# A change to a kernel

A Trainium2 kernel in raw Bass. Each change is traced through the code before it is run; then its result is given, and at the end why.

## The inputs

From the reference program:

~~~python
D_MODEL = 1024
BATCH = 1
SEQ = 256
DEPTH = 2
MIX_WIDTH = D_MODEL
POOL_WIDTH = MIX_WIDTH // 2
POOL_WINDOWS = (2, 4, 8, 16)
N_POOL_GROUPS = len(POOL_WINDOWS)
POOL_GROUP = POOL_WIDTH // N_POOL_GROUPS
ATTN_WIDTH = MIX_WIDTH - POOL_WIDTH
HEAD_DIM = 64
N_HEADS = ATTN_WIDTH // HEAD_DIM
N_KV_HEADS = 2
GQA_GROUP = N_HEADS // N_KV_HEADS
WINDOW = 128
BLOCK = 128
Q_OFF = POOL_WIDTH
K_OFF = Q_OFF + N_HEADS * HEAD_DIM
V_OFF = K_OFF + N_KV_HEADS * HEAD_DIM
IN_WIDTH = V_OFF + N_KV_HEADS * HEAD_DIM
N_KEYS = 128
N_EXPERTS = N_KEYS * N_KEYS
PEER_HEADS = 8
PEER_TOPK = 16
D_KEY = 256
D_HALF = D_KEY // 2
PEER_CHUNK = 128
RMS_EPS = 1e-6
N_MOD = 6
GRID_W = 64
ROPE_THETA = 10000.0
EPS = 1e-6
NEG_INF = -1e30
Q_BLOCK = 128
MLA_HEADS = 4
MLA_Q_RANK = 192
MLA_KV_RANK = 128
MLA_NOPE_DIM = 64
MLA_ROPE_DIM = 32
MLA_V_DIM = 64
DIFF_HEADS = 4
DIFF_QK_DIM = 32
DIFF_V_DIM = 64
SWA_Q_HEADS = 4
SWA_KV_HEADS = 2
SWA_GROUP = SWA_Q_HEADS // SWA_KV_HEADS
SWA_HEAD_DIM = 64
def setup_inputs(seed=0):
    out = dict(first_inputs(seed))
    for name, value in second_inputs(seed + 1).items():
        if name != "x":
            out[name + "_2"] = value
    return out
def setup_inputs(seed=0):
    import zlib
    import numpy as np
    out = dict(_drawn_inputs(seed))
    spreads = {}
    factors = {'norm2_g': 3.08,
     'q_norm_g': 5.02,
     'k_norm_g': 4.904,
     'mla_q_norm_g_2': 6.429,
     'diff_lambda_q1_2': 3.85,
     'diff_lambda_k1_2': 4.184,
     'diff_lambda_q2_2': 5.688,
     'diff_lambda_k2_2': 8.0,
     'diff_subln_g_2': 2.725,
     'swa_sinks_2': 8.0,
     'attn_sinks': 5.49,
     'out_g_mla_2': 2.982}
    for name, (base, spread) in spreads.items():
        noise = np.random.default_rng([zlib.crc32(name.encode()), seed]).standard_normal(out[name].shape)
        drawn = base * np.exp(spread * noise) if base else spread * noise
        out[name] = __import__('jax').numpy.asarray(drawn.astype(out[name].dtype))
    for name, factor in factors.items():
        out[name] = (out[name] * factor).astype(out[name].dtype)
    return out
~~~

## The kernel

This version passes the check below. Parts that the changes do not touch are left out, as marked.

~~~python
import math
from contextlib import ExitStack
import numpy as np
import concourse.bass as bass
from concourse import mybir
F32 = mybir.dt.float32
I32 = mybir.dt.int32
U32 = mybir.dt.uint32
ALU = mybir.AluOpType
ACT = mybir.ActivationFunctionType
AX = mybir.AxisListType.X
L = 2
SLOTS = 11
SLOT = 2048
AHEAD = 2
WIDE = 4
BATCH = 1
LIGHT = "light"
STEPS = 50
SPARE = 3
OWN = 1
SKEW = 2
PACE = 0
PAR = 3720
TINY = -3.0e38
EPS = 1e-6
C_ID, C_ND, C_ROPE, C_IOTA, C_END = 0, 128, 640, 1024, 1040
C_SM = C_ND
P1 = dict(n1=(0, 1024), n2=(1024, 1024), ps=(2048, 512), qg=(2560, 64), kg=(2624, 64), sink=(2688, 8), mg=(2696, 1024))
P2 = dict(n1=(0, 1024), n2=(1024, 1024), q=(2048, 192), kv=(2240, 128), lam=(2368, 128), sub=(2496, 64), sink=(2560, 4),
          oa=(2564, 256), oc=(2820, 256), od=(3076, 256))
X_CQ, X_CKV, X_KR, X_BQ, X_BV, X_SQ, X_SK, X_SV, X_NQ, X_NK, X_NV = 0, 192, 320, 352, 864, 1120, 1376, 1504, 1632, 1888, 2144
class Token:
    def __init__(self, sem, value=None):
        self.sem, self.value, self.used = sem, value, False
class Engine:
    def __init__(self, sem, chained=False):
        self.sem, self.items, self.chained, self.last = sem, [], chained, None
    def __call__(self, waits, fn):
        tok = Token(self.sem)
        self.items.append((flat([waits, self.last]), fn, tok, None))
        if self.chained:
            self.last = tok
        return tok
    def dma(self, waits, fn, sem, value):
        tok = Token(sem, value)
        self.items.append((flat(waits), fn, None, sem))
        return tok
    def number(self):
        n = 0
        for _, _, tok, _ in self.items:
            if tok is not None and tok.used:
                n += 1
                tok.value = n
    def emit(self, eng):
        seen = {}
        for waits, fn, tok, sem in self.items:
            for w in waits:
                if seen.get(id(w.sem), 0) < w.value:
                    seen[id(w.sem)] = w.value
                    eng.wait_ge(w.sem, w.value)
            ins = fn(eng)
            if sem is not None:
                ins.then_inc(sem, 16)
            elif tok is not None and tok.used:
                ins.then_inc(tok.sem, 1)
def flat(waits):
    out = []
    for w in waits:
        if isinstance(w, (list, tuple)):
            out += flat(w)
        elif w is not None:
            w.used = True
            out.append(w)
    return out
def bc(ap, shape):
    return ap.to_broadcast(shape)
def build(nc, I, out):
    with ExitStack() as ctx:
        def sb(name, n, dt=F32):
            return ctx.enter_context(nc.sbuf_tensor(name, [128, n], dt))
        def sem(name):
            return ctx.enter_context(nc.semaphore(name))
        X = sb("X", 2048)[:, :].rearrange("p (t d) -> p t d", t=2)
        MOD = sb("MOD", 5120)[:, :]
        G2 = sb("G2", 2048)[:, :]
        PARB = sb("PARB", PAR)[:, :]
        HT = sb("HT", 2048)[:, :].rearrange("p (c s) -> p c s", c=8)
        H = sb("H", 2048)[:, :].rearrange("p (t d) -> p t d", t=2)
        PRJ = sb("PRJ", 2560)[:, :]
        QK = sb("QK", 6144)[:, :]
        CST = sb("CST", C_END)[:, :]
        ONES = sb("ONES", 128)[:, :]
        ACC = sb("ACC", 1024)[:, :].rearrange("p (b n) -> p b n", b=2)
        DG = sb("DG", 4 * 128)[:, :].rearrange("p (b n) -> p b n", b=4)
        CREP = DG[:, 0:3, :]
        SC = sb("SC", 512)[:, :]
        GATE = sb("GATE", 256)[:, :]
        AV = sb("AV", 256)[:, :]
        EID = sb("EID", 256, I32)[:, :]
        TV = sb("TV", 2 * 64)[:, :]
        TI = sb("TI", 2 * 64, U32)[:, :]
        TC = sb("TC", 256)[:, :]
        RNG = sb("RNG", SLOTS * SLOT)[:, :]
        PS = ctx.enter_context(nc.psum_tensor("PS", [128, 8, 512], F32))
        pe, act, dve, pool, sp = (Engine(sem("s_" + n), n in ("act", "dve")) for n in ("pe", "act", "dve", "pool", "sp"))
        ld = [sem(f"ld{u}") for u in range(SLOTS)]
        ga = [sem(f"ga{u}") for u in range(SLOTS)]
        s_par, s_mod, s_x, s_out = sem("s_par"), sem("s_mod"), sem("s_x"), sem("s_out")
        s_md, s_row = sem("s_md"), sem("s_row")
        ident = CST[:, C_ID:C_ID + 128]
        JVS = [QK[:, 5120:6144]]
        slots = dict(free=[(u, []) for u in range(SLOTS)], n={})
        class Item:
            def __init__(self):
                self.u, self.waits = slots["free"].pop(0)
                self.ap = RNG[:, self.u * SLOT:(self.u + 1) * SLOT]
            def count(self, sem):
                slots["n"][id(sem)] = slots["n"].get(id(sem), 0) + 16
                return sem, slots["n"][id(sem)]
            def release(self, *toks):
                slots["free"].append((self.u, list(toks)))
        def load(src, n):
            it = Item()
            dst = it.ap[:, 0:n]
            it.tok = sp.dma(it.waits, lambda e: e.dma_start(dst, src), *it.count(ld[it.u]))
            it.ap = dst
            return it
        def stream(srcs):
            todo, under = list(srcs), []
            while todo or under:
                while todo and len(under) < 1 + AHEAD:
                    under.append(load(*todo.pop(0)))
                yield under.pop(0)
        bank = dict(free=[[] for _ in range(8)], next=0, pair=0, pairs=(2,))
        def single():
            b = 4 + bank["next"] % 4
            bank["next"] += 1
            return b, bank["free"][b]
        turn = dict(n=0, sc=0)
        def evac(dst, src, waits, scale=1.0):
            turn["n"] += 1
            if turn["n"] % 2:
                return act(waits, lambda e: e.activation(dst, src, ACT.Copy, scale=scale))
            if scale == 1.0:
                return dve(waits, lambda e: e.tensor_copy(dst, src))
            return dve(waits, lambda e: e.tensor_scalar(dst, src, scale, None, ALU.mult))
        def scratch(n):
            if turn["sc"] % 512 + n > 512:
                turn["sc"] += 512 - turn["sc"] % 512
            c = turn["sc"] % 512
            turn["sc"] += n
            return SC[:, c:c + n]
        def tt(dst, a, b, op, waits):
            return dve(waits, lambda e: e.tensor_tensor(dst, a, b, op))
        def stt(dst, a, s, b, op0, op1, waits):
            return dve(waits, lambda e: e.scalar_tensor_tensor(out=dst, in0=a, scalar=s, in1=b, op0=op0, op1=op1))
        def ts(dst, a, s1, s2, op0, op1, waits):
            if op1 is None:
                return dve(waits, lambda e: e.tensor_scalar(dst, a, s1, None, op0))
            return dve(waits, lambda e: e.tensor_scalar(dst, a, s1, s2, op0, op1))
        def mm(dst, a, b, start, stop_, waits=()):
            return pe(waits, lambda e: e.matmul(dst, a, b, start=start, stop=stop_))
        t_cst = sp.dma([], lambda e: e.dma_start(CST, I["cst"]), s_x, 16)
        COND = scratch(24)
        t_c = sp.dma([t_cst], lambda e: e.dma_start(COND[:, 0:8], I["cT"]), s_x, 32)
        t_x = sp.dma([t_c], lambda e: e.dma_start(X, I["x"].rearrange("(t p) d -> p t d", p=128)), s_x, 48)
        EPSC = sb("EPSC", 1)[:, :]
        SKB = sb("SKB", 256)[:, :]
        BB = ACC.rearrange("p b n -> p (b n)")
        s_bb = sem("s_bb")
        s_sm = sem("s_sm")
        s_row2 = [sem("s_row0"), sem("s_row1")]
        s_sk = sem("s_sk")
        t_one = dve([], lambda e: e.memset(ONES, 1.0))
        t_eps = dve([], lambda e: e.memset(EPSC, EPS))
        k1 = act([t_c], lambda e: e.activation(COND[:, 8:16], COND[:, 0:8], ACT.Exp, scale=-1.0))
        k1 = ts(COND[:, 8:16], COND[:, 8:16], 1.0, None, ALU.add, None, [k1])
        k1 = dve([k1], lambda e: e.reciprocal(COND[:, 8:16], COND[:, 8:16]))
        t_cond = tt(COND[:, 16:24], COND[:, 0:8], COND[:, 8:16], ALU.mult, [k1])
        t_rep = None
        for k in range(3):
            src = COND[:, 21 + k:22 + k]
            dst = CREP[:, k, :]
            t_rep = dve([t_cond], lambda e, dst=dst, src=src: e.tensor_copy(dst, bc(src, [128, 128])))
        st = dict(x=[[t_x], [t_x]], par=[], mod=[], ht=[], h=[[], []], prj=[], qa=[], qb=[], grp=[[], []], acc=[[], []],
                  npar=0, nmod=0, row=[[], []], gi=0, dg=[[] for _ in range(4)], dn=0, tv=[[], []], tn=0)
        def load_par(src, n):
            st["npar"] += 16
            t = sp.dma(st["par"], lambda e: e.dma_start(PARB[:, 0:n], src.partition_broadcast(128)), s_par, st["npar"])
            st["par"] = []
            return t
        def ada(l):
            if l == 0:
                tb = sp.dma([], lambda e: e.dma_start(MOD, I["bada"][0][0:5120].partition_broadcast(128)), s_mod, 16)
                tb2 = sp.dma([tb], lambda e: e.dma_start(G2[:, 0:1024], I["bada"][0][5120:6144].partition_broadcast(128)),
                             s_mod, 32)
            else:
                tb2 = None
            ws = stream([(I["wada"][l * 24 + b], 2048) for b in range(24)])
            done = []
            for b in range(24):
                w = next(ws)
                wv = w.ap.rearrange("p (k n) -> p k n", k=8)
                a = ACC[:, b % 2, 0:256]
                t = ts(a, wv[:, 0, :], COND[:, 16:17], None, ALU.mult, None, [w.tok, t_cond, st["acc"][b % 2]])
                for k in range(1, 5):
                    t = stt(a, wv[:, k, :], COND[:, 16 + k:17 + k], a, ALU.mult, ALU.add, [t])
                yield
                bk, fr = single()
                for k in range(3):
                    mm(PS[:, bk, 0:256], CREP[:, k, :], wv[:, 5 + k, :], k == 0, False, [w.tok, t_rep, fr])
                p = mm(PS[:, bk, 0:256], ONES, a, False, True, [t, t_one])
                w.release(p, t)
                st["acc"][b % 2] = [p]
                yield
                if l == 0:
                    m = MOD[:, b * 256:(b + 1) * 256] if b < 20 else G2[:, (b - 20) * 256:(b - 19) * 256]
                    t = tt(m, PS[:, bk, 0:256], m, ALU.add, [p, tb2])
                else:
                    m = ACC[0:1, b % 2, 256:512]
                    t = act([p, st["row"][b % 2]], lambda e, m=m, bk=bk: e.activation(m, PS[0:1, bk, 0:256], ACT.Copy))
                    dr = I["modd"][0:1, b * 256:(b + 1) * 256]
                    d = sp.dma([t], lambda e, m=m, dr=dr: e.dma_start(dr, m), s_row2[b % 2], 16 * (b // 2 + 1))
                    st["row"][b % 2] = [d]
                bank["free"][bk] = [t]
            st["ada"] = [t] if l == 0 else st["row"][0] + st["row"][1]
        def rstd(srcs, D, waits):
            n = len(srcs)
# ... lines 230 to 255 left out
        def norm(g, b, waits):
            s, ts_ = rstd([X[:, 0, :], X[:, 1, :]], 1024.0, [st["x"][0], st["x"][1]])
            hs = []
            for t in range(2):
                k = stt(H[:, t, :], X[:, t, :], s[:, t:t + 1], g, ALU.mult, ALU.mult, [ts_, waits, st["h"][t]])
                if b is not None:
                    k = tt(H[:, t, :], H[:, t, :], b, ALU.add, [k])
                hs.append(k)
            toks, last = transpose_tm(H, HT, hs, st["ht"])
            st["ht"] = []
            st["h"] = [[last], [last]]
            return toks, hs
        def tokens_by(hT, w, width, t, k8, waits, fr, bk):
            wv = w.ap.rearrange("p (k n) -> p k n", k=k8)
            for k in range(k8):
                p = mm(PS[:, bk, 0:width], hT[:, k, t * 128:(t + 1) * 128], wv[:, k, :], k == 0, k == k8 - 1,
                       [w.tok, waits, fr])
            return p
        def residual(items, hT, waits):
            for j, w in enumerate(items):
                for t in range(2):
                    bk, fr = single()
                    p = tokens_by(hT, w, 256, t, 8, waits, fr, bk)
                    xs = X[:, t, j * 256:(j + 1) * 256]
                    v = tt(xs, PS[:, bk, 0:256], xs, ALU.add, [p, st["x"][t]])
                    bank["free"][bk] = [v]
                    st["x"][t] = [v]
                w.release(p)
            st["ht"] = [p]
# ... lines 285 to 297 left out
        def group(t, maps, keys, scale, waits, Y, ycol, res, bias=None, sink=None, lam=None):
            n, it = len(maps), Item()
            nk = keys // 128
            P = it.ap[:, 0:1024].rearrange("p (i k) -> p i k", i=4)[:, 0:n, 0:keys]
            PT = it.ap[:, 1024:2048]
# ... lines 303 to 309 left out
            src, ready, pfree = sc, p, it.waits
            if bias is not None:
                ready = bias(P, sc, [p, pfree])
                src, pfree = P, []
# ... lines 314 to 316 left out
            k = dve([ready], lambda e: e.reduce_max(mx, src, AX))
            if sink is not None:
                k = tt(mx, mx, sink, ALU.max, [k])
            k = ts(ng, mx, -scale, None, ALU.mult, None, [k])
            for i in range(n):
                a = act([k, pfree], lambda e, i=i: e.activation(P[:, i, :], src[:, i, :], ACT.Exp, bias=ng[:, i:i + 1],
                                                                scale=scale, accum_out=rs[:, i:i + 1]))
            if bias is None:
                bank["free"][b0] = bank["free"][b0 + 1] = [a]
            if sink is not None:
                k = tt(mx, sink, mx, ALU.subtract, [k])
                e1 = act([k], lambda e: e.activation(mx, mx, ACT.Exp))
            yield
            ls = a
            if sink is not None:
                ls = tt(rs, rs, mx, ALU.add, [e1, a])
            r = dve([ls], lambda e: e.reciprocal(rd, rs))
            no, PO = n, P
            if lam is not None:
                no = n // 2
                k = r
# ... lines 338 to 364 left out
            o = PS[:, bk, 0:no * 64]
            if lam is not None:
                v = dve([p, st["yfree"]], lambda e: e.tensor_copy(Y[:, t, ycol:ycol + no * 64], o))
            else:
# ... lines 369 to 372 left out
            res.append((v, p))
        def overlapped(gens, wide=2):
            live, todo = [], list(gens)
            while live or todo:
                if todo and len(live) < wide:
                    live.append(todo.pop(0))
                for g in list(live):
                    if next(g, 0) == 0:
                        live.remove(g)
                yield
        def advance(gen):
            for _ in range(3):
                if next(gen, None) is not LIGHT:
                    return
        def after(ready, gen):
            while not ready():
                yield
            yield from gen
        def run(gen):
            for _ in gen:
                pass
# ... lines 394 to 396 left out
        JS = QK[:, 2048:3072]
        JD = QK[:, 3072:4096]
        HALF = QK[:, 4096:4608].rearrange("p (b i s) -> p b i s", b=2, i=2)
        S = QK[:, 4608:5120].rearrange("p (b i s) -> p b i s", b=2, i=2)
        st.update(kt=[[], []], qt=[], pl=[], half=[[], []], s=[[], []], pj=[[], []], hfree=[[], []], htf=[[], []])
        st.update(eid=[[], []])
        def norm1t(t, g, b, waits):
            s, tr = rstd([X[:, t, :]], 1024.0, [st["x"][t]])
            yield
            k = stt(H[:, t, :], X[:, t, :], s[:, 0:1], g, ALU.mult, ALU.mult, [tr, waits, st["hfree"][t]])
            hs = tt(H[:, t, :], H[:, t, :], b, ALU.add, [k])
            yield
            yield from transposed(t, hs)
        def transposed(t, hs):
# ... lines 411 to 424 left out
            st["hready"], st["htready"] = hs, out
        def mix(l, t, tk):
            c = lambda k: PARB[:, P1[k][0]:P1[k][0] + P1[k][1]]
            sh1, sc1, g1, sh2, sc2 = (MOD[:, i * 1024:(i + 1) * 1024] for i in range(5))
            if t == 0:
# ... lines 430 to 432 left out
                if l > 0:
                    t1 = sp.dma([st["ada"], st["modf"]], lambda e: e.dma_start(
                        MOD, I["modd"][0, 0:5120].partition_broadcast(128)), s_md, 16)
                    t2 = sp.dma([t1], lambda e: e.dma_start(
                        G2[:, 1024:2048], I["modd"][0, 5120:6144].partition_broadcast(128)), s_md, 32)
                    t3 = t2
                    for a0 in range(0, 6144, 1024):
# ... lines 440 to 444 left out
                        yield
                    st["ada"] = st["bf"]
                m1 = stt(sc1, sc1, 1.0, c("n1"), ALU.add, ALU.mult, [st["ada"], tp])
                m2 = stt(sc2, sc2, 1.0, c("n2"), ALU.add, ALU.mult, [st["ada"], tp])
                st["m"] = [m1, m2, tp]
                st["tp"] = tp
# ... lines 451 to 511 left out
                def bias(P, sc, waits, hg=hg, nd=nd):
                    for i in range(4):
                        k = stt(P[:, i, :], nd[:, 0:(t + 1) * 128], 2.0 ** -(hg * 4 + i + 1), sc[:, i, :],
                                ALU.mult, ALU.add, waits)
                    return k
# ... lines 517 to 595 left out
        def vmax(dst, src, waits):
            return dve(waits, lambda e: e.max(dst, src))
        def vindex(dst, top, src, waits):
            return dve(waits, lambda e: e.max_index(dst, top, src))
        def vreplace(dst, top, src, waits):
            return dve(waits, lambda e: e.match_replace(dst, top, src, TINY))
        def topk(t, h, S, ready, tk):
# ... lines 603 to 633 left out
            JF = JS[:, 256:288]
# ... lines 635 to 650 left out
            tk.append((c6, g))
        st.update(h2=[[], []], gate=[[], []], ada=[], modf=[], bf=[])
        def experts(l, t, tk, own, behind):
            owed, done = 0.0, 0
# ... lines 655 to 671 left out
            for b in range(128 // BATCH):
# ... lines 673 to 690 left out
                pend.append((its, j1 + b * BATCH))
                if len(pend) > SKEW:
                    k, p, lt = finish(*pend.pop(0))
                if len(tk) < 8:
                    for _ in range(OWN):
                        advance(own)
                if len(tk) == 8:
                    run(own)
                if len(tk) == 8 and behind is not None:
                    owed += max(0.0, (STEPS - done) / max(1, 128 // BATCH - SPARE - b))
                    while owed >= 1:
                        owed -= 1
# ... lines 703 to 707 left out
            for hf in range(2):
                xs = X[:, t, hf * 512:(hf + 1) * 512]
                k2 = tt(JD[:, 0:512], PS[:, hf, :], g2[:, hf * 512:(hf + 1) * 512], ALU.mult, [p, st["ada"]])
                v = tt(xs, JD[:, 0:512], xs, ALU.add, [k2, st["x"][t]])
                bank["free"][hf] = [v]
# ... lines 713 to 716 left out
        def rope(dst, src, n, half, tab, tmp, waits):
            cc = tab[:, 0:2 * half].rearrange("p (a b) -> p a b", a=2)
            ss = tab[:, 2 * half:4 * half].rearrange("p (a b) -> p a b", a=2)
            for z in range(2):
                c = bc(cc[:, z, :].unsqueeze(1), [128, n, half])
                k = tt(dst[:, :, z, :], src[:, :, z, :], c, ALU.mult, waits)
                s = bc(ss[:, z, :].unsqueeze(1), [128, n, half])
                k = tt(tmp[:, :, z, :], src[:, :, 1 - z, :], s, ALU.mult, waits)
            for z in range(2):
                k = tt(dst[:, :, z, :], dst[:, :, z, :], tmp[:, :, z, :], ALU.add, [k])
            return k
        def block2(l, tp):
# ... lines 729 to 743 left out
            Y = H
            st["yfree"] = [st["h"][0], st["h"][1]]
            A = QK[:, 0:2048].rearrange("p (i s) -> p i s", i=8)
            B = QK[:, 2048:6144].rearrange("p (i s) -> p i s", i=16)
# ... lines 748 to 751 left out
                lk = c("lam")[:, z * 64 + 32:z * 64 + 64]
                k = dve([tp, st.get("jva", [])], lambda e, lq=lq, lk=lk, z=z: e.tensor_tensor_reduce(
                    out=JVS[0][:, 0:32], in0=lq, in1=lk, scale=1.0, scalar=0.0, op0=ALU.mult, op1=ALU.add,
                    accum_out=ls[:, z:z + 1]))
            st["jv"] = [k]
            k = act([k], lambda e: e.activation(ls[:, 2:4], ls[:, 0:2], ACT.Exp))
            tlam = stt(ls[:, 4:5], ls[:, 2:3], lam0, ls[:, 3:4], ALU.add, ALU.subtract, [k])
            lam = ls[:, 4:5]
            wu = load(I["wuq"][l], 768)
            ct = Item()
            wk = load(I["wukv"][l], 512)
            KVB = PRJ[:, 0:1024].rearrange("p (t n) -> p t n", t=2)
            QF = PRJ[:, 1024:1792].rearrange("p (t n) -> p t n", t=2)
            TMP = PRJ[:, 1792:2560]
            tmpf = st["prj"]
            kv_t, qd = [], []
            lastqk = []
            for t in range(2):
                s, tr = rstd([prj[:, t, X_CQ:X_CQ + 192]], 192.0, [[pj[t]]])
                k1 = stt(prj[:, t, X_CQ:X_CQ + 192], prj[:, t, X_CQ:X_CQ + 192], s[:, 0:1], c("q"), ALU.mult, ALU.mult,
                         [tr, tp])
                s2, tr2 = rstd([prj[:, t, X_CKV:X_CKV + 128]], 128.0, [[pj[t]]])
                k2 = stt(prj[:, t, X_CKV:X_CKV + 128], prj[:, t, X_CKV:X_CKV + 128], s2[:, 0:1], c("kv"), ALU.mult,
                         ALU.mult, [tr2, tp])
                bk, fr = single()
                for (dd, a) in ((PS[:, bk, 0:128], prj[:, t, 0:128]), (PS[0:64, bk, 128:256], prj[:, t, 128:192]),
                                (PS[:, bk, 256:384], prj[:, t, X_CKV:X_CKV + 128])):
                    p = pe([k1, k2, fr, t_cst], lambda e, dd=dd, a=a: e.transpose(dd, a, ident))
                CT = ct.ap[:, t * 384:(t + 1) * 384]
                v1 = act([p, ct.waits], lambda e, CT=CT, bk=bk: e.activation(CT[:, 0:128], PS[:, bk, 0:128], ACT.Copy))
                v2 = act([v1], lambda e, CT=CT, bk=bk: e.activation(CT[0:64, 128:256], PS[0:64, bk, 128:256], ACT.Copy))
                v3 = act([v2], lambda e, CT=CT, bk=bk: e.activation(CT[:, 256:384], PS[:, bk, 256:384], ACT.Copy))
                bank["free"][bk] = [v1, v2, v3]
                wuv = wu.ap.rearrange("p (k n) -> p k n", k=2)
                bk, fr = single()
                mm(PS[:, bk, 0:384], CT[:, 0:128], wuv[:, 0, :], True, False, [v1, v2, v3, wu.tok, fr])
                pq = mm(PS[:, bk, 0:384], CT[0:64, 128:256], wuv[0:64, 1, :], False, True)
                kq = dve([pq, tmpf], lambda e, t=t, bk=bk: e.tensor_copy(QF[:, t, :], PS[:, bk, 0:384]))
                bank["free"][bk] = [kq]
                bk, fr = single()
                pk = mm(PS[:, bk, :], CT[:, 256:384], wk.ap, True, True, [wk.tok, fr])
                kk_ = act([pk, tmpf], lambda e, t=t, bk=bk: e.activation(KVB[:, t, :], PS[:, bk, :], ACT.Copy))
                bank["free"][bk] = [kk_]
                tab = rp(t)[:, 0:64]
                qv = QF[:, t, :].rearrange("p (i d) -> p i d", i=4)
                RQ = TMP[:, 0:128].rearrange("p (i d) -> p i d", i=4)
                kr_ = rope(RQ.rearrange("p i (a b) -> p i a b", a=2), qv[:, :, 64:96].rearrange("p i (a b) -> p i a b", a=2),
                           4, 16, tab, TMP[:, 128:256].rearrange("p (i a b) -> p i a b", i=4, a=2), [kq, t_cst, lastqk])
                kq2 = dve([kr_], lambda e, qv=qv, RQ=RQ: e.tensor_copy(qv[:, :, 64:96], RQ))
                RK = TMP[:, 256:288]
                kr2 = rope(RK.rearrange("p (i a b) -> p i a b", i=1, a=2),
                           prj[:, t, X_KR:X_KR + 32].rearrange("p (i a b) -> p i a b", i=1, a=2), 1, 16, tab,
                           TMP[:, 288:320].rearrange("p (i a b) -> p i a b", i=1, a=2), [pj[t], t_cst])
                KF = TMP[:, 320:704].rearrange("p (i d) -> p i d", i=4)
                kf1 = dve([kk_], lambda e, t=t, KF=KF: e.tensor_copy(
                    KF[:, :, 0:64], KVB[:, t, 0:256].rearrange("p (i d) -> p i d", i=4)))
                kf2 = dve([kr2], lambda e, KF=KF, RK=RK: e.tensor_copy(KF[:, :, 64:96], bc(RK.unsqueeze(1), [128, 4, 32])))
                a1, _ = heads_T(A[:, 0:4, :], [qv[:, i, :] for i in range(4)], 96, t, [kq2], st["qa"])
                a2, p2 = heads_T(A[:, 4:8, :], [KF[:, i, :] for i in range(4)], 96, t, [kf1, kf2], st["qa"])
                lastqk = [p2]
                qd += a1 + a2
                kv_t.append(kk_)
            wu.release(pq)
            wk.release(pk)
            ct.release(pk)
            latent, diff, window, near = [], [], [], []
            gm = []
            for t in range(2):
                maps = [(A[0:96, i, t * 128:(t + 1) * 128], A[0:96, 4 + i, :],
                         lambda kc, i=i: KVB[:, kc, 256 + i * 64:256 + (i + 1) * 64]) for i in range(4)]
                gm.append(group(t, maps, 256, 96.0 ** -0.5, [qd, kv_t], Y, 0, latent))
            RB = PRJ[:, 1024:1536]
            RT = PRJ[:, 1536:2048]
            prev = p2
            qdd = []
            for t in range(2):
                v = prj[:, t, X_BQ:X_BQ + 512].rearrange("p (i a b) -> p i a b", i=16, a=2)
                k = rope(RB.rearrange("p (i a b) -> p i a b", i=16, a=2), v, 16, 16, rp(t)[:, 0:64],
                         RT.rearrange("p (i a b) -> p i a b", i=16, a=2), [pj[t], prev])
                a, prev = heads_T(B, [RB[:, i * 32:(i + 1) * 32] for i in range(16)], 32, t, [k], [st["qb"], st["plf"]])
                qdd += a
            gd = []
            for t in range(2):
                for hg in range(2):
                    maps = [(B[0:32, hg * 4 + i, t * 128:(t + 1) * 128], B[0:32, 8 + hg * 4 + i, :],
                             lambda kc, i=i, hg=hg: prj[:, kc, X_BV + (hg * 2 + i // 2) * 64:X_BV + (hg * 2 + i // 2 + 1) * 64])
                            for i in range(4)]
                    gd.append(group(t, maps, 256, 32.0 ** -0.5, [qdd, tlam], Y, 256 + hg * 128, diff, lam=lam))
            qs, qn = [], []
            def window_heads():
                pv = prev
                for t in range(2):
                    v = prj[:, t, X_SQ:X_SQ + 384].rearrange("p (i a b) -> p i a b", i=6, a=2)
                    k = rope(RB[:, 0:384].rearrange("p (i a b) -> p i a b", i=6, a=2), v, 6, 32, rp(t)[:, 64:192],
                             RT[:, 0:384].rearrange("p (i a b) -> p i a b", i=6, a=2), [pj[t], pv])
                    yield
                    fr = [w for _, w in latent]
                    a, pv = heads_T(A[:, 0:4, :], [RB[:, i * 64:(i + 1) * 64] for i in range(4)], 64, t, [k], fr, 0.125)
                    b, pv = heads_T(A[:, 4:6, :], [RB[:, i * 64:(i + 1) * 64] for i in range(4, 6)], 64, t, [k], fr)
                    qs.extend(a + b)
                st["prj"] = [pv]
            gw = []
            for t in range(2):
                sm = CST[:, C_SM + t * 256:C_SM + (t + 1) * 256]
                def bias(P, sc, waits, sm=sm):
                    return tt(P, sc, bc(sm.unsqueeze(1), [128, 4, 256]), ALU.add, [waits, st["smw"]])
                maps = [(A[0:64, i, t * 128:(t + 1) * 128], A[0:64, 4 + i // 2, :],
                         lambda kc, i=i: prj[:, kc, X_SV + (i // 2) * 64:X_SV + (i // 2 + 1) * 64]) for i in range(4)]
                gw.append(group(t, maps, 256, 1.0, qs, Y, 512, window, bias=bias, sink=c("sink")))
            def near_heads():
                fr = [w for _, w in diff]
                for t in range(2):
                    a, _ = heads_T(B[:, 0:4, :], [prj[:, t, X_NQ + i * 64:X_NQ + (i + 1) * 64] for i in range(4)], 64, t,
                                   [pj[t]], fr, 0.125)
                    b, _ = heads_T(B[:, 4:8, :], [prj[:, t, X_NK + i * 64:X_NK + (i + 1) * 64] for i in range(4)], 64, t,
                                   [pj[t]], fr)
                    qn.extend(a + b)
                    yield
            gn = []
            for t in range(2):
                def bias(P, sc, waits, t=t):
                    nb = load(I["nab"][l * 2 + t], 1024)
                    k = tt(P, sc, nb.ap.rearrange("p (i k) -> p i k", i=4), ALU.add, [waits, nb.tok])
                    nb.release(k)
                    return k
                maps = [(B[0:64, i, t * 128:(t + 1) * 128], B[0:64, 4 + i, :],
                         lambda kc, i=i: prj[:, kc, X_NV + i * 64:X_NV + (i + 1) * 64]) for i in range(4)]
                gn.append(group(t, maps, 256, 1.0, qn, Y, 768, near, bias=bias))
            gw = [after(lambda: len(qs) >= 4, g) for g in gw]
            gn = [after(lambda: len(qn) >= 4, g) for g in gn]
            run(overlapped([*gm, gd[0], gd[1], gd[2], after(lambda: len(latent) == 2, window_heads()), gd[3], gw[0],
                            after(lambda: len(diff) == 4, near_heads()), gw[1], *gn], WIDE))
            last = [w for r in (latent, diff, window, near) for _, w in r]
            st["qa"], st["qb"], st["plf"], st["mod"] = last, last, [], last
            st["prj"] = st["prj"] + last
            ym = [[v for r in (latent, diff, window, near) for v, _ in r]] * 2
            hs = []
            s, tr = rstd([Y[:, t, o:o + 256] for t in range(2) for o in (0, 512, 768)], 256.0,
                         [ym[t] for t in range(2) for _ in range(3)])
            for t in range(2):
                for i, (o, g) in enumerate(((0, "oa"), (512, "oc"), (768, "od"))):
                    yy = Y[:, t, o:o + 256]
                    k = stt(yy, yy, s[:, t * 3 + i:t * 3 + i + 1], c(g), ALU.mult, ALU.mult, [tr, tp])
                yb = Y[:, t, 256:512].rearrange("p (i d) -> p i d", i=4)
                jb = JVS[0][:, 0:256].rearrange("p (i d) -> p i d", i=4)
                k2 = tt(jb, yb, yb, ALU.mult, [ym[t], st["jva"]])
                q = scratch(4)
                k2 = dve([k2], lambda e, q=q, jb=jb: e.reduce_sum(q, jb, AX))
                st["jv"] = [k2]
                k2 = act([k2], lambda e, q=q: e.activation(q, q, ACT.Sqrt, bias=EPSC, scale=1.0 / 64))
                k2 = dve([k2], lambda e, q=q: e.reciprocal(q, q))
                k2 = tt(yb, yb, bc(q.unsqueeze(2), [128, 4, 64]), ALU.mult, [k2])
                k2 = stt(yb, yb, 1.0 - lam0, bc(c("sub").unsqueeze(1), [128, 4, 64]), ALU.mult, ALU.mult, [k2])
                hs.append([k, k2])
            yt, last = transpose_tm(Y, HT, hs, st["ht"])
            st["h"] = [[last], [last]]
            residual([load(I["wout2"][l * 4 + j], 2048) for j in range(4)], HT, [yt])
            hts, _ = norm(c("n2"), None, [tp])
            st["par"] = hts
            AT = QK[:, 2048:3072].rearrange("p (b i s) -> p b i s", b=2, i=2)
            atf = [st["qb"], st["qb"]]
            last = None
            def down(b, at, wd):
                for t in range(2):
                    for hf in range(2):
                        for i in range(2):
                            p = mm(PS[:, t * 2 + hf, :], AT[:, b % 2, i, t * 128:(t + 1) * 128],
                                   wd.ap[:, i * 1024 + hf * 512:i * 1024 + (hf + 1) * 512], b == 0 and i == 0,
                                   b == 15 and i == 1, [at, wd.tok, bank["free"][t * 2 + hf]])
                wd.release(p)
                atf[b % 2] = [p]
                return p
            pend = None
            for b in range(16):
                w = load(I["wup"][l * 16 + b], 2048)
                wd = load(I["wdn"][l * 16 + b], 2048)
                wv = w.ap.rearrange("p (k n) -> p k n", k=8)
                bk, fr = single()
                for i in range(2):
                    for k in range(8):
                        p = mm(PS[:, bk, i * 256:(i + 1) * 256], wv[:, k, i * 128:(i + 1) * 128], HT[:, k, :],
                               k == 0, k == 7, [w.tok, hts, fr])
                pv = PS[:, bk, :].rearrange("p (i s) -> p i s", i=2)
                dst = AT[:, b % 2, :, :]
                r1 = act([p, atf[b % 2]], lambda e, dst=dst, pv=pv: e.activation(dst, pv, ACT.Relu))
                at = tt(dst, dst, dst, ALU.mult, [r1])
                bank["free"][bk] = [r1]
                w.release(p)
                st["ht"] = [p]
                if pend is not None:
                    down(*pend)
                pend = (b, at, wd)
            p = down(*pend)
            st["qb"] = [p]
            for t in range(2):
                for hf in range(2):
                    xs = X[:, t, hf * 512:(hf + 1) * 512]
                    v = tt(xs, PS[:, t * 2 + hf, :], xs, ALU.add, [p, st["x"][t]])
                    bank["free"][t * 2 + hf] = [v]
                st["x"][t] = [v]
        def counted(k, g):
            n = 0
            for r in g:
                n += r is None
                yield r
            print("STEPS", k, n)
        run(ada(0))
        heads = {(l, t): [] for l in range(L) for t in range(2)}
        order = [(l, t) for l in range(L) for t in range(2)]
        gens = {k: counted(k, mix(*k, heads[k])) for k in order}
        second = ada(1)
        own = gens[(0, 0)]
        for _ in range(200):
            if heads[(0, 0)]:
                break
            next(own)
            for _ in range(2):
                next(second, None)
        run(second)
        st["dg"] = [st["acc"][0] + st["acc"][1]] * 4
        for i, k in enumerate(order):
            behind = gens[order[i + 1]] if i + 1 < 4 else None
            experts(*k, heads[k], gens[k], behind)
            run(gens[k])
        st["qa"] = st["qt"] + st["kt"] + st["pl"]
        st["qb"] = st["x"][1] + st["half"][0] + st["half"][1]
        st["mod"] = st["x"][0] + st["x"][1]
        st["h"] = [st["x"][0] + st["htf"][0], st["x"][1]]
        st["ht"] = st["htf"][0] + st["htf"][1]
        st["par"] = st["x"][0] + st["x"][1]
        st["plf"] = []
        bank["pairs"] = (0, 2)
        t_sm = sp.dma([st["x"]], lambda e: e.dma_start(CST[:, C_SM:C_SM + 512], I["sm"]), s_sm, 16)
        JVS[0] = ACC.rearrange("p b n -> p (b n)")
        st["jv"], st["smw"] = [st["bf"], st["acc"]], [t_sm]
        for l in range(L):
            tp = load_par(I["par2"][l], 3332)
            block2(l, tp)
        tp = load_par(I["fing"], 1024)
        s, tr = rstd([X[:, 0, :], X[:, 1, :]], 1024.0, st["x"])
        for t in range(2):
            k = stt(X[:, t, :], X[:, t, :], s[:, t:t + 1], PARB[:, 0:1024], ALU.mult, ALU.mult, [tr, tp])
            st["x"][t] = [k]
        ov = out.rearrange("(t p) d -> p t d", p=128)
        t_o = sp.dma([st["x"]], lambda e: e.dma_start(ov, X), s_out, 16)
        sp([t_o], lambda e: e.nop())
        for e in (pe, act, dve, pool, sp):
            e.number()
        block = ctx.enter_context(nc.Block())
        @block.sync
        def _(e):
            sp.emit(e)
        @block.gpsimd
        def _(e):
            pool.emit(e)
        @block.scalar
        def _(e):
            act.emit(e)
        @block.vector
        def _(e):
            dve.emit(e)
        @block.tensor
        def _(e):
            pe.emit(e)
def constants():
    f = np.float32
    cst = np.zeros((128, C_END), f)
    cst[:, C_ID:C_ID + 128] = np.eye(128, dtype=f)
    pos = np.arange(256)
    q = pos.reshape(2, 128)
    d = q[:, :, None] - pos[None, None, :]
    nd = np.where((d >= 0) & (d < 128), -d.astype(f), f(-1e30))
    cst[:, C_ND:C_ND + 512] = nd.transpose(1, 0, 2).reshape(128, 512)
    sm = np.where(np.abs(d) <= 128, f(0), f(-1e30))
    tabs = []
    for dim in (32, 64):
        inv = (f(1.0) / (f(10000.0) ** (np.arange(0, dim, 2, dtype=f) / f(dim)))).astype(f)
        ang = (np.arange(256, dtype=f)[:, None] * inv[None, :]).astype(f)
        c, s = np.cos(ang).astype(f), np.sin(ang).astype(f)
        tabs += [c, c, -s, s]
    tab = np.concatenate(tabs, axis=1)
    cst[:, C_ROPE:C_ROPE + 384] = tab.reshape(2, 128, 192).transpose(1, 0, 2).reshape(128, 384)
    cst[:, C_IOTA:C_IOTA + 16] = np.arange(16, dtype=f)
    mg = np.zeros((4, 256, 256), f)
    for g, w in enumerate((2, 4, 8, 16)):
        dd = pos[None, :] - pos[:, None]
        mg[g] = np.where((dd >= 0) & (dd < w), f(1) / np.minimum(pos + 1, w).astype(f)[None, :], f(0))
        mg[g] -= np.eye(256, dtype=f)
    mg = mg.reshape(4, 2, 128, 2, 128).transpose(3, 2, 1, 0, 4)
    return cst, mg, sm.transpose(1, 0, 2).reshape(128, 512)
def layout(v):
    f = np.float32
    a = {k: np.asarray(x) for k, x in v.items()}
    def cols(w, n):
        l_, k, m = w.shape
        w = w.reshape(l_, k // 128, 128, m // n, n).transpose(0, 3, 2, 1, 4)
        return np.ascontiguousarray(w).reshape(l_ * (m // n), 128, (k // 128) * n)
    cst, mg, sm = constants()
    o = {"cst": cst, "sm": np.ascontiguousarray(sm.astype(f))}
    o["x"] = a["x"].reshape(256, 1024)
    o["mg0"], o["mg1"] = mg[0, :, 0:1].reshape(128, 512), mg[1].reshape(128, 1024)
    o["cT"] = np.ascontiguousarray(a["c"].reshape(8, 128).T)
    o["wada"] = cols(a["w_ada"], 256)
    o["bada"] = a["b_ada"]
    par = np.concatenate([a["norm1_g"], a["norm2_g"], a["pool_scale"], a["q_norm_g"], a["k_norm_g"], a["attn_sinks"],
                          a["mix_norm_g"]], axis=1)
    o["par1"] = par
    o["win1"] = cols(a["w_in"], 256)
    o["poolw"] = np.ascontiguousarray(a["pool_w"].transpose(0, 2, 1, 3)).reshape(L, 128, 512)
    o["wout1"] = cols(a["w_out"], 256)
    o["wq"] = cols(a["peer_wq"], 256)
    o["skT"] = np.ascontiguousarray(a["peer_subkeys"].transpose(0, 3, 1, 2)).reshape(L, 128, 256)
    for l in range(L):
        o[f"uv{l}"] = np.concatenate([a["peer_u"][l], a["peer_v"][l]], axis=1)
    o["par2"] = np.concatenate([a["norm1_g_2"], a["norm2_g_2"], a["mla_q_norm_g_2"], a["mla_kv_norm_g_2"],
                                a["diff_lambda_q1_2"], a["diff_lambda_k1_2"], a["diff_lambda_q2_2"], a["diff_lambda_k2_2"],
                                a["diff_subln_g_2"], a["swa_sinks_2"], a["out_g_mla_2"], a["out_g_swa_2"],
                                a["out_g_na_2"]], axis=1)
    o["fing"] = a["final_norm_g_2"]
    o["win2"] = cols(a["w_in_2"], 240)
    wuq = np.zeros((L, 256, 384), f)
    wuq[:, 0:192] = a["mla_w_uq_2"]
    o["wuq"] = np.ascontiguousarray(wuq.reshape(L, 2, 128, 384).transpose(0, 2, 1, 3)).reshape(L, 128, 768)
    o["wukv"] = np.concatenate([a["mla_w_uk_2"], a["mla_w_uv_2"]], axis=2)
    pos = np.arange(256)
    r, c = pos // 64, pos % 64
    start = np.clip(c - 8, 0, 48)
    inside = (c[None, :] >= start[:, None]) & (c[None, :] < start[:, None] + 16)
    ri = r[None, :] - r[:, None] + 7
    ci = np.clip(c[None, :] - c[:, None] + 15, 0, 30)
    nab = np.where(inside[None, None], a["na_rpb_2"][:, :, ri, ci], f(-1e30)).astype(f)
    o["nab"] = np.ascontiguousarray(nab.reshape(L, 4, 2, 128, 256).transpose(0, 2, 3, 1, 4)).reshape(L * 2, 128, 1024)
    o["wout2"] = cols(a["w_out_2"], 256)
    o["wup"] = cols(a["w_up_2"], 256)
    wd = a["w_down_2"].reshape(L, 16, 2, 128, 1024).transpose(0, 1, 3, 2, 4)
    o["wdn"] = np.ascontiguousarray(wd).reshape(L * 16, 128, 2048)
    return {k: np.ascontiguousarray(x) for k, x in o.items()}
def declare(nc, arrays):
    I = {k: nc.dram_tensor("in_" + k, a.shape, mybir.dt.from_np(a.dtype), kind="ExternalInput").ap()
         for k, a in arrays.items()}
    I["modd"] = nc.dram_tensor("modd", (1, 6144), F32).ap()
    out = nc.dram_tensor("out_x", (256, 1024), F32, kind="ExternalOutput").ap()
    build(nc, I, out)
def kernel(**inputs):
    import concourse.bacc as _bacc
    from concourse.bass_utils import run_bass_kernel_spmd as _run
    arrays = layout(inputs)
    nc = _bacc.Bacc("TRN2", target_bir_lowering=False, num_devices=1)
    declare(nc, arrays)
    r = _run(nc, [{"in_" + k: a for k, a in arrays.items()}], core_ids=[0])
    return r.results[0]["out_x"].reshape(1, 256, 1024)
~~~

## The check

Each version is built for the chip and then run in the instruction-level simulator with its race detector on. The run must end, and the outputs must be finite and agree with the reference within bounds. A version can fail by a data race, a semaphore race, a deadlock, NaN or inf, wrong values, a read of memory that it has not written, or a refusal by the build. The simulator fills memory that was never written with NaN and refuses most reads of bytes that still belong to an earlier tile.

## Change 1, to the kernel above

~~~diff
--- before.py
+++ after.py
@@ -19,7 +19,7 @@
 STEPS = 50
 SPARE = 3
 OWN = 1
-SKEW = 2
+SKEW = 1
 PACE = 0
 PAR = 3720
 TINY = -3.0e38
@@ -949,23 +949,16 @@
                     v = tt(xs, PS[:, t * 2 + hf, :], xs, ALU.add, [p, st["x"][t]])
                     bank["free"][t * 2 + hf] = [v]
                 st["x"][t] = [v]
-        def counted(k, g):
-            n = 0
-            for r in g:
-                n += r is None
-                yield r
-            print("STEPS", k, n)
-        run(ada(0))
         heads = {(l, t): [] for l in range(L) for t in range(2)}
         order = [(l, t) for l in range(L) for t in range(2)]
-        gens = {k: counted(k, mix(*k, heads[k])) for k in order}
+        gens = {k: mix(*k, heads[k]) for k in order}
         second = ada(1)
         own = gens[(0, 0)]
         for _ in range(200):
             if heads[(0, 0)]:
                 break
             next(own)
-            for _ in range(2):
+            for _ in range(3):
                 next(second, None)
         run(second)
         st["dg"] = [st["acc"][0] + st["acc"][1]] * 4
~~~

### Trace

1. The hunks in order.
   - `SKEW = 2` becomes `SKEW = 1`. It touches `pend` in `experts`, and through `finish` the ring slots, DG columns and output banks.
   - The wrapper `counted` and its print go away.
   - `run(ada(0))` goes away. It touched MOD (5120 columns), G2 columns 0:1024, ACC, banks 4 to 7, `s_mod`, 24 weight loads and `st["ada"]`.
   - `gens` now holds `mix(*k, heads[k])` directly.
   - The inner loop advances `ada(1)` three times per trip instead of two.

2. SKEW: the printed lines are `pend.append((its, j1 + b * BATCH))` and `if len(pend) > SKEW: k, p, lt = finish(*pend.pop(0))`. With SKEW 2 the first finish comes at b=2, handling b=0. With SKEW 1 it comes at b=1, handling b=0. At b=64 it handles 63, and at b=127 it handles 126, leaving one entry for the tail rather than two. Could this exhaust the slots? Fewer entries stay pending, so fewer of the 11 slots are held. The tail drain and the body of `finish` are left out. The printed part shows less holding and no new access.

3. `counted` yields each `r` unchanged and increments only a local n. `advance` tests `next(gen, None) is not LIGHT` and `run` merely iterates, so a bare `mix` generator hands them the same values. STEPS is a constant, not a product of the wrapper. That removal is neutral.

4. Three advances per trip: one ada block has its ACC accumulation before its first yield, its matmuls before its second, and its evacuation at the start of the next advance. The old trips were (acc0, mm0), (evac0+acc1, mm1). The new ones are (acc0, mm0, evac0+acc1), (mm1, evac1+acc2, mm2), (evac2+acc3, mm3, evac3+acc4). In both versions some trips leave a bank with matmuls issued and its evacuation not yet recorded while `next(own)` runs. Four `single()` calls in that gap would be needed to return to the same bank; the parts of `mix` that could make them are left out, and the gap existed with two advances. After `run(second)` block 23 is complete in any case.

5. Ring use by ada(1): `stream` fills to three loads before yielding, and `w.release(p, t)` occurs before the next item is requested. At most three stand loaded or in use at once, the same as before: one in `w` and two in `under`, refilled to three only after the release. Sequence numbers per slot come from `it.count(ld[it.u])`, with waits from the earlier release. Reordering between generators keeps this bookkeeping consistent.

6. Next the removed `run(ada(0))`. Which other line supplies what it wrote? Inside `ada`, only `if l == 0:` starts `e.dma_start(MOD, I["bada"][0][0:5120].partition_broadcast(128))` on `s_mod` and the G2 transfer `G2[:, 0:1024]`. Only the second `if l == 0:` does `t = tt(m, PS[:, bk, 0:256], m, ALU.add, [p, tb2])`, for b=0 at MOD 0:256, b=10 at MOD 2560:2816, b=19 at MOD 4864:5120 and b=23 at G2 768:1024. None of these instructions is created now.

7. Can `second = ada(1)` fill in? With l=1 its destination is `ACC[0:1, b % 2, 256:512]` and then the DRAM row `I["modd"][0:1, b * 256:(b + 1) * 256]`. At b=0 that is modd 0:256, at b=12 it is 3072:3328, and at b=23 it is 5888:6144. The semaphore values run 16 to 192 on each of the two row semaphores. MOD is untouched by it. The weights are also those of layer 1, `I["wada"][l * 24 + b]`.

8. The only other printed writer of MOD from outside data is in `mix`, behind `if l > 0:`, where modd is broadcast into MOD. For `mix(0, 0)` that branch is skipped. Lines 430 to 432 are left out in front of it; the printed `tp` is a parameter token used next, and no printed line there supplies MOD.

9. The first printed arithmetic on MOD in layer 0 is `m1 = stt(sc1, sc1, 1.0, c("n1"), ALU.add, ALU.mult, [st["ada"], tp])`. Here sc1 is MOD 1024:2048. `st["ada"]` is still the empty list from `st.update(... ada=[] ...)` unless ada(1) has ended, so only `tp` gates it, beside the previous token of the chained VectorE. No wait is unsatisfiable: nothing waits on `s_mod`, whose sole issuers are gone. The instruction therefore starts and evaluates (unwritten + 1) * n1. `m2` does the same on sc2, MOD 4096:5120.

10. What value is met? MOD is a dedicated `sb("MOD", 5120)` buffer, and the simulator fills unwritten memory with NaN. VectorE arithmetic on it carries NaN into sc1, then through `norm1t`, `k = stt(H[:, t, :], X[:, t, :], s[:, 0:1], g, ...)`, into H, the transposed tokens and the projections. The layer-0 gates are NaN too: `k2 = tt(JD[:, 0:512], PS[:, hf, :], g2[...], ...)` then adds into X. X is never reloaded, so the final norm would emit NaN.

11. Could a race or a hang be met first? The removed writes leave no second party on MOD before layer 1, and ada(1)'s startup does not need ada(0): `t_cond`, `t_rep` and `t_one` are all still created above. `st["acc"]` and `bank["free"]` begin as empty lists, which is valid for first use. `BB` also aliases ACC, with its loading lines left out; its printed tokens show nothing changed for that order.

12. Weighing: the SKEW and pacing edits show no fault in the printed lines. The dropped modulation pass is certain on every schedule: layer 0 takes scales, shifts and gates from SBUF that nobody wrote. This is a read of unwritten bytes, and its manifestation under a NaN fill, with no refusal described for plain buffers, is a non-finite result at m1 and onward. The forecast is NaN, with an outright unwritten-read report as the near alternative.

Verdict before the run: it produces NaN or inf (chance of passing: 2 in 100).

### Result

The version read memory that it had not written, or went out of bounds.

~~~text
RuntimeError: Attempt to read data for sbuf tensor MOD (id: 7) accessed memory that's uninitialized
~~~

## Trying a fix

Steps 6 and 9 found this: the uninitialized sbuf tensor MOD (id: 7) is the buffer that only the deleted `run(ada(0))` filled before layer 0. The message names no reader; `m1` on `sc1` is the first printed one. G2 columns 0:1024 need the same pass.

~~~diff
--- before.py
+++ after.py
@@ -950,4 +950,5 @@
                     bank["free"][t * 2 + hf] = [v]
                 st["x"][t] = [v]
+        run(ada(0))
         heads = {(l, t): [] for l in range(L) for t in range(2)}
         order = [(l, t) for l in range(L) for t in range(2)]
~~~

The pass writes MOD and G2 0:1024 and leaves its last VectorE token in `st["ada"]` before `m1` is created. With three advances, ada(1) can end sooner and replace that token, but the chained VectorE keeps the MOD writes ahead of its later reads. `SKEW = 1` only finishes entries earlier. The remaining risk is in the left-out bodies of `finish` and `mix`, which could hide a wait tied to the old pacing; the printed lines show none. Chance of passing: 90 in 100.

The patched version passed the check.

The run confirms that restoring `run(ada(0))` cures the fault, with `SKEW = 1`, three advances per trip and the bare `mix` generators kept; it was not run on a chip. Only the deletion of that call is given up, and it was the fault. The run tests these edits together, none of them alone. That the left-out bodies of `finish` and `mix` hide no trouble was a guess, which the pass supports for the simulator only.

## Why change 1 failed

The check states the deciding rule: a version fails by a read of memory that it has not written. Before the change, the whole pass of `ada(0)` was created ahead of `gens`, and its last VectorE token stood in `st["ada"]` when `m1` was created. A chip would be harmed too, by the code: layer 0 would use whatever MOD held in place of its computed scales and shifts (not run).

The trace in hindsight. The cause was right, but the predicted outcome was NaN, while the run stopped with a refused read. Steps 6 to 8 decided the cause and hold.

Step 9, "The instruction therefore starts and evaluates", is false: reads of MOD before any write are refused, so `m1` could not evaluate. Step 12, "a non-finite result at m1 and onward", is false for the same reason, although it names the refusal as the alternative. Its clause "with no refusal described for plain buffers" is also false: the check lists "a read of memory that it has not written" as a failure of its own. Step 10's NaN chain was never reached.

Steps 2, 4, 8, 10 and 11 lean on left-out lines: `finish`, the bank calls in `mix`, the lines before the `l > 0` branch, the layer-0 gate `g2`, and the loads through `BB`. The patched version keeps `SKEW = 1` and three advances per trip, which settles the doubts of steps 2 and 4 for the simulator only.

To carry over. When a change deletes a call to a setup generator that also runs with another argument, check which branch of it writes each buffer, and whether any remaining call takes that branch before the first read.
